# A change to a kernel

A Trainium2 kernel in Tile for eight cores. Each change is traced through the code before it is run; then its result is given, and at the end why.

## The inputs

From the reference program:

~~~python
D_MODEL = 2048
BATCH = 1
SEQ = 512
DEPTH = 1
D_MIX = D_MODEL
CHUNK = 128
SGU_GROUPS = 8
SGU_DIM = (D_MIX // 2) // SGU_GROUPS
SGU_WIDTH = SGU_GROUPS * SGU_DIM
HEAD_DIM = 64
N_Q_HEADS = (D_MIX // 2) // HEAD_DIM
N_KV_HEADS = 2
WINDOW = 128
ATTN_WIDTH = N_Q_HEADS * HEAD_DIM
KV_WIDTH = N_KV_HEADS * HEAD_DIM
IN_WIDTH = 2 * SGU_WIDTH + ATTN_WIDTH + 2 * KV_WIDTH
PEER_HEADS = 8
N_KEYS = 128
N_EXPERTS = N_KEYS * N_KEYS
PEER_TOPK = 16
D_QUERY = 256
EXPERT_BLOCK = 128
EPS = 1e-6
kernel_name = "hybrid_gmlp_swa_sink_peer_block"
_first_inputs = setup_float32
_narrow_inputs = setup_float32
_drawn_inputs = setup_float32
def setup_float32(seed: int = 0) -> dict:
    key = jax.random.key(0)
    ks = jax.random.split(key, 16)
    L = DEPTH
    def nrm(k, shape, scale):
        return jax.random.normal(k, shape, jnp.float32) * scale
    return {
        "x": nrm(ks[0], (BATCH, SEQ, D_MODEL), 1.0),
        "norm1_g": 1.0 + nrm(ks[1], (L, D_MODEL), 0.01),
        "w_in": nrm(ks[2], (L, D_MODEL, IN_WIDTH), D_MODEL ** -0.5),
        "sgu_ln_g": 1.0 + nrm(ks[3], (L, SGU_GROUPS, SGU_DIM), 0.01),
        "sgu_ln_b": nrm(ks[4], (L, SGU_GROUPS, SGU_DIM), 0.01),
        "w_spatial": nrm(ks[5], (L, SGU_GROUPS, CHUNK, CHUNK), CHUNK ** -0.5),
        "b_spatial": 1.0 + nrm(ks[6], (L, SGU_GROUPS, CHUNK), 0.01),
        "attn_sinks": nrm(ks[7], (L, N_Q_HEADS), 0.5),
        "w_out": nrm(ks[8], (L, D_MIX, D_MODEL), D_MIX ** -0.5),
        "norm2_g": 1.0 + nrm(ks[9], (L, D_MODEL), 0.01),
        "w_query": nrm(ks[10], (L, D_MODEL, PEER_HEADS * D_QUERY), D_MODEL ** -0.5),
        "sub_keys": nrm(ks[11], (L, 2, N_KEYS, D_QUERY // 2), (D_QUERY // 2) ** -0.5),
        "expert_down": nrm(ks[12], (L, N_EXPERTS, D_MODEL), D_MODEL ** -0.5),
        "expert_up": nrm(ks[13], (L, N_EXPERTS, D_MODEL), PEER_HEADS ** -0.5),
        "norm_f_g": 1.0 + nrm(ks[14], (D_MODEL,), 0.01),
    }
def setup_float32(seed=0):
    import zlib
    import numpy as np
    out = dict(_first_inputs(seed))
    spreads = {}
    factors = {}
    for name, (base, spread) in spreads.items():
        noise = np.random.default_rng([zlib.crc32(name.encode()), seed]).standard_normal(out[name].shape)
        drawn = base * np.exp(spread * noise) if base else spread * noise
        out[name] = __import__('jax').numpy.asarray(drawn.astype(out[name].dtype))
    for name, factor in factors.items():
        out[name] = (out[name] * factor).astype(out[name].dtype)
    return out
def setup_float32(seed=0):
    out = dict(_narrow_inputs(seed))
    wider = {'norm1_g': 4.32,
     'sgu_ln_g': 7.29,
     'sgu_ln_b': 7.58,
     'b_spatial': 5.83,
     'attn_sinks': 11.51,
     'norm2_g': 3.79,
     'norm_f_g': 6.27}
    for name, times in wider.items():
        mean = out[name].mean()
        out[name] = (mean + times * (out[name] - mean)).astype(out[name].dtype)
    return out
def setup_float32(seed=0):
    import zlib
    import numpy as np
    out = dict(_drawn_inputs(seed))
    spreads = {}
    factors = {}
    for name, (base, spread) in spreads.items():
        noise = np.random.default_rng([zlib.crc32(name.encode()), seed]).standard_normal(out[name].shape)
        drawn = base * np.exp(spread * noise) if base else spread * noise
        out[name] = __import__('jax').numpy.asarray(drawn.astype(out[name].dtype))
    for name, factor in factors.items():
        out[name] = (out[name] * factor).astype(out[name].dtype)
    return out
def setup_inputs():
    return {k: jnp.asarray(v).astype(jnp.bfloat16) for k, v in setup_float32(0).items()}
~~~

## The kernel

This version passes the check below. Parts that the changes do not touch are left out, as marked.

~~~python
from contextlib import ExitStack
import concourse.bass as bass
import concourse.tile as tile
from concourse import mybir
BF = mybir.dt.bfloat16
F32 = mybir.dt.float32
U32 = mybir.dt.uint32
ALU = mybir.AluOpType
ACTF = mybir.ActivationFunctionType
AX = mybir.AxisListType
ALL = ("core_a", "core_b", "hbm")
GROUPS = [list(range(8))]
# ... lines 13 to 29 left out
def kernel(tc, ins, outs):
# ... lines 31 to 35 left out
    wq_d = ins["w_query"][0]
    down_d = ins["expert_down"][0]
    up_d = ins["expert_up"][0]
    pid = nc.sync.partition_id()
    es = ExitStack()
    with es:
# ... lines 42 to 44 left out
        P = es.enter_context(tc.sbuf_pool(name="persist", bufs=1))
        PS = es.enter_context(tc.psum_pool(name="ps", bufs=1))
        def pg(shape=(128, 512), dt=F32, name="pg"):
            return PS.tile(list(shape), dt, name=name, tag="g", bufs=4)
        def pt(shape=(128, 1024), dt=BF, name="pt"):
            return PS.tile(list(shape), dt, name=name, tag="t", bufs=2)
        def pd(shape=(128, 1024), dt=BF, name="pd"):
            return PS.tile(list(shape), dt, name=name, tag="d", bufs=2)
        ident = P.tile([128, 128], BF, name="ident")
        blk1 = P.tile([128, 128], BF, name="blk1")
        half = P.tile([128, 1], F32, name="half")
        dT = [P.tile([128, 16, 128], BF, name=f"dT{i}") for i in range(16)]
        h2T = P.tile([128, 2, 8, 2, 256], BF, name="h2T")
# ... lines 58 to 61 left out
        rbc2 = P.tile([128, 512], BF, name="rbc2")
# ... lines 63 to 65 left out
        A = p1.enter_context(tc.sbuf_pool(name="p1", bufs=1))
# ... lines 67 to 70 left out
        snk = A.tile([128, 2], BF, name="snk")
# ... lines 72 to 75 left out
        wq = A.tile([128, 16, 256], BF, name="wq")
        dns = []
        def load_dn():
# ... lines 79 to 83 left out
            src = down_d[128 * i:128 * (i + 1), :]
            if i in ON_PE:
                nc.sync.dma_start(out=dn, in_=src)
            else:
                for e in range(4):
                    nc.sync.dma_start(out=dn[:, 512 * e:512 * (e + 1)],
# ... lines 90 to 96 stand in the diff
            return i, hf, tp
        def dp_ev(st, eng="a"):
            i, hf, tp = st
            dst = dT[i][:, 8 * hf:8 * hf + 8, :].rearrange("p k e -> p (k e)")
            if eng == "a":
                nc.scalar.copy(dst, tp[:])
            else:
                nc.vector.tensor_copy(dst, tp[:])
        def dpv(i, hf):
            v = dns[i].rearrange("p (e b k) -> p k e b", e=4, k=16)
            nc.vector.transpose(dT[i][:, 8 * hf:8 * hf + 8, :].rearrange("p k (e a) -> p k e a", e=4),
                                v[:, 8 * hf:8 * hf + 8])
        onef = A.tile([128, 128], F32, name="onef")
        oneb = A.tile([128, 128], BF, name="oneb")
# ... lines 111 to 115 left out
        g1T = A.tile([128, 16], F32, name="g1T")
        ss = A.tile([128, 4], F32, name="ss")
        rstd = A.tile([128, 4], F32, name="rstd")
        dg = A.tile([128, 4, 128], BF, name="dg")
        rbc1 = A.tile([128, 512], F32, name="rbc1")
        g2T = A.tile([128, 2], F32, name="g2T")
        wspT = A.tile([128, 128], BF, name="wspT")
        snf = A.tile([128, 2], F32, name="snf")
        vk = A.tile([128, 4, 192], BF, name="vk")
        vg = A.tile([128, 4, 128], BF, name="vg")
        qT = A.tile([128, 512], BF, name="qT")
        ut = A.tile([128, 512], BF, name="ut")
# ... lines 128 to 132 left out
        bst = A.tile([128, 4, 6], F32, name="bst")
        mv = A.tile([128, 4, 2], F32, name="mv")
        rs = A.tile([128, 4], F32, name="rs")
        vn = A.tile([128, 4, 128], BF, name="vn")
        aT = A.tile([128, 512], BF, name="aT")
# ... lines 138 to 144 left out
        dflat = [t[:].rearrange("p k e -> p (k e)") for t in dT]
        xs = [dflat[12 + T] for T in range(4)]
        wi = [dflat[8 + c].rearrange("p (k c) -> p k c", k=4) for c in range(4)]
        junk = dflat[5]
        xT = A0.tile([128, 16, 512], BF, name="xT")
        w_v = w_in.rearrange("(k p) c -> p k c", p=128)
# ... lines 151 to 173 stand in the diff
        nc.gpsimd.affine_select(out=ident[:], in_=ident[:], compare_op=ALU.is_equal, fill=0.0,
                                base=0, pattern=[[-1, 128]], channel_multiplier=1)
        nc.gpsimd.dma_start(out=wsp[:], in_=ins["w_spatial"][0, 0])
        nc.gpsimd.dma_start(out=g2s[:], in_=ins["norm2_g"][:])
        nc.gpsimd.dma_start(out=bsp[:], in_=ins["b_spatial"][0])
        nc.gpsimd.dma_start(out=snk[:], in_=ins["attn_sinks"][:].to_broadcast([128, 2]))
        nc.gpsimd.memset(onef[:], 1.0)
        nc.gpsimd.memset(half[:], -0.5)
        nc.gpsimd.memset(oneb[:], 1.0)
# ... lines 183 to 196 left out
        gfl = ins["norm_f_g"].rearrange("(c n) -> c n", c=8).unsqueeze(1).to_broadcast([8, 16, 256])
        def rsqrt(dst, src, scale):
            nc.gpsimd.tensor_scalar(out=dst, in0=src, scalar1=scale, scalar2=EPS, op0=ALU.mult, op1=ALU.add)
            nc.gpsimd.tensor_tensor(out=dst, in0=dst, in1=half[:, 0:1].to_broadcast([128, dst.shape[-1]]), op=ALU.pow)
        def keep_warm(n, warm=None):
            if warm is None:
                warm = pd((128, 512), F32, name="warm")
            for _ in range(n):
                nc.tensor.matmul(warm[:], zero[:, 0:128], zero[:], start=True, stop=True)
        keep_warm(10)
        smp = pt(name="smp")
        nc.tensor.transpose(smp[:, 0:16], gsm[:], ident[0:16, 0:16])
        nc.vector.tensor_copy(g1T[:], smp[:, 0:16])
# ... lines 210 to 213 left out
        cc = C1.enter_context(tc.collective(replica_groups=GROUPS, sems=8,
                                            shared_outs=[t[:] for t in aTf + bTf + sq8] + [h2T[:]]))
        bT = A0.tile([128, 512], BF, name="bT")
        scr = A0.tile([1, 8], BF, name="scr")
        def after(ap):
            nc.sync.dma_start(out=scr[:], in_=ap)
        def xpose(T):
            for hf in range(2):
                tp = pt() if hf == 0 else pd()
                for k in range(8):
                    kk = hf * 8 + k
                    nc.tensor.transpose(tp[:, 128 * k:128 * (k + 1)], xs[T][:, 128 * kk:128 * (kk + 1)], ident[:])
                dst = xT[:, hf * 8:hf * 8 + 8, 128 * T:128 * (T + 1)]
                src = tp[:].rearrange("p (k t) -> p k t", k=8)
                if hf == 0:
                    nc.vector.tensor_copy(dst, src)
                else:
# ... lines 231 to 321 stand in the diff
                nc.vector.bn_aggr(out=mv[:, T, :], in_=bst[:, T, :])
            rsqrt(rs[:, 2 * p:2 * p + 2], mv[:, 2 * p:2 * p + 2, 1], 1.0)
        def ln_apply(p):
            for T in (2 * p, 2 * p + 1):
                nc.gpsimd.tensor_scalar(out=vn[:, T, :], in0=vg[:, T, :], scalar1=mv[:, T, 0:1], scalar2=rs[:, T:T + 1],
                                        op0=ALU.subtract, op1=ALU.mult)
        def keys(p):
            cs = slice(256 * p, 256 * p + 256)
            tk = pt((128, 256), name="tk")
            for b in range(2):
                nc.tensor.transpose(tk[:, 128 * b:128 * (b + 1)], vk[:, 2 * p + b, 64:192], ident[:])
            nc.vector.tensor_copy(kz[0][0:64, cs], tk[0:64, :])
            nc.vector.tensor_copy(kz[1][64:128, cs], tk[64:128, :])
# ... lines 335 to 341 stand in the diff
                    T = 2 * p + b
                    lo = 128 if T == 0 else 0
                    nc.tensor.matmul(sc[:, b, lo:256], qT[:, 128 * T:128 * (T + 1)],
                                     kz[h][:, 128 * T - 128 + lo:128 * T + 128], start=False, stop=(b == 1))
        def maxes(p):
            for h in range(2):
# ... lines 348 to 361 stand in the diff
        def exps(p):
            for h in range(2):
                for b in range(2):
                    T = 2 * p + b
                    nc.scalar.activation(out=pb[p][:, h, b, :], in_=scs[p, h][:, b, :], func=ACTF.Exp,
                                         scale=rstd8[:, T:T + 1], bias=nmx[:, p, h, b:b + 1],
                                         accum_out=den[:, p, h, b:b + 1])
                if h == 0:
                    nc.scalar.activation(out=esk[:, p], in_=esk[:, p], func=ACTF.Exp)
        sps = {}
        def gated_mix(p):
            sp = sps[p] = pt((128, 256), F32, name="sp")
            for b in range(2):
                nc.tensor.matmul(sp[:, 128 * b:128 * (b + 1)], vn[:, 2 * p + b, :], wspT[:], start=(b == 0), stop=(b == 1))
        def gated_out(p):
            cs = slice(256 * p, 256 * p + 256)
            nc.vector.scalar_tensor_tensor(out=at[:, cs].rearrange("p (b t) -> p b t", b=2),
                                           in0=sps[p][:].rearrange("p (b t) -> p b t", b=2), scalar=gT[:],
                                           in1=Cb[:].unsqueeze(1).to_broadcast([128, 2, 128]), op0=ALU.mult, op1=ALU.add)
        def gated_mul(p):
            cs = slice(256 * p, 256 * p + 256)
            nc.vector.tensor_tensor(out=aT[:, cs], in0=at[:, cs], in1=uT[:, cs], op=ALU.mult)
        def gated_send(p):
            ia = cc.remote_dma_broadcast_einops(aTf[p][:], aT[:, 256 * p:256 * p + 256], remote_sem=cc.sems[p],
                                                repeat="R p x -> S p R x")
            cc.wait_inc(cc.sems[p], ia, acquire=[aTf[p][:]])
        tpps, pTs, obs = {}, {}, {}
        def norm_add(p, h):
            nc.vector.tensor_tensor(out=den[:, p, h], in0=den[:, p, h], in1=esk[:, p, h], op=ALU.add)
        def norm_rec(p, h):
            nc.vector.reciprocal(den[:, p, h], den[:, p, h])
        def att_norm(p, h):
            if h == 0:
                tpps[p] = pt((128, 2, 2, 2, 128), name="tpp")
            for b in range(2):
                nc.vector.tensor_scalar(out=pb[p][:, h, b, :], in0=pb[p][:, h, b, :], scalar1=den[:, p, h, b:b + 1],
                                        scalar2=None, op0=ALU.mult)
                for s in range(2):
# ... lines 400 to 406 stand in the diff
        def att_out(p, h):
            if h == 0:
                obs[p] = pt((128, 256), F32, name="ob")
            for b in range(2):
                T = 2 * p + b
                ss_ = [1] if T == 0 else [0, 1]
                for s in ss_:
                    nc.tensor.matmul(obs[p][64 * h:64 * h + 64, 128 * b:128 * (b + 1)], vk[:, T - 1 + s, 0:64],
                                     pTs[p, h][:, b, s, :], start=(s == ss_[0]), stop=(s == 1))
        def att_send(p):
            cs = slice(256 * p, 256 * (p + 1))
# ... lines 418 to 429 stand in the diff
        nc.tensor.transpose(smq[:, 4:5], lng[0:1, 0, :], ident[0:1, 0:1])
# ... lines 431 to 488 stand in the diff
            for d in range(2):
                for b in range(2):
                    nc.tensor.matmul(xps[p][d][:, 128 * b:128 * (b + 1)], xo[:, 2 * p + b, d:256:2], ident[:],
                                     start=(b == 0), stop=False)
        def x_part(p, z, d, last=False):
            for k in range(8):
                nc.tensor.matmul(xps[p][d][:], wo[:, 8 * z + k, d:256:2], (aTf, bTf)[z][p][:, k, :],
                                 start=False, stop=(last and k == 7))
        def x_evac(p):
            cs = slice(256 * p, 256 * (p + 1))
            nc.vector.tensor_scalar(out=h2l[p][:, 0, :], in0=xps[p][0][:], scalar1=g2T[:, 0:1], scalar2=None, op0=ALU.mult)
            nc.scalar.activation(out=h2l[p][:, 1, :], in_=xps[p][1][:], func=ACTF.Copy, scale=g2T[:, 1:2])
            ih = cc.remote_dma_broadcast_einops(h2T[:, p].rearrange("p c d x -> p (c d x)"),
                                                h2l[p][:].rearrange("p d x -> p (d x)"),
                                                remote_sem=cc.sems[4 + p], repeat="R (i c) x -> S (R i) (c x)",
                                                sizes=dict(i=16, c=8))
            cc.wait_inc(cc.sems[4 + p], ih, acquire=[h2T[:, p]])
            for d in range(2):
                nc.scalar.activation(out=x2q[p][:, d, :], in_=xps[p][d][:], func=ACTF.Square)
            for d in range(2):
                nc.scalar.copy(xr[:, d, cs], xps[p][d][:])
        def x_sq(p):
            ssp = pt((1, 256), F32, name="ssp")
            for d in range(2):
                nc.tensor.matmul(ssp[:], oneb[:, 0:1], x2q[p][:, d, :], start=(d == 0), stop=(d == 1))
            nc.vector.tensor_copy(ssr[p][:], ssp[:])
            isq = cc.remote_dma_broadcast_einops(sq8[p][:], ssr[p][:], remote_sem=cc.sems[6 + p], repeat="R p x -> S (R p) x")
            cc.wait_inc(cc.sems[6 + p], isq, acquire=[sq8[p][:]])
        def x_trans(T):
            xtp = pt((128, 256), name="xtp")
            for d in range(2):
                nc.tensor.transpose(xtp[:, 128 * d:128 * (d + 1)], xr[:, d, 128 * T:128 * (T + 1)], ident[:])
            nc.scalar.copy(xt[:, T, :].rearrange("p (m d) -> p d m", d=2), xtp[:].rearrange("p (d m) -> p d m", d=2))
        qps = []
        def q_part(p, k0, k1):
            if k0 == 0:
                qps.append(pg((128, 2, 256), name="qp"))
            for kk in range(k0, k1):
                for s in range(2):
                    nc.tensor.matmul(qps[p][:, s, :], wq[:, kk, 128 * s:128 * (s + 1)], h2T[:, p, kk // 2, kk % 2, :],
                                     start=(kk == 0 and s == 0), stop=(kk == 15 and s == 1))
# ... lines 530 to 533 left out
        def r2_col(p):
            r2p = pt((128, 2), F32, name="r2p")
            for b in range(2):
                nc.tensor.matmul(r2p[:, b:b + 1], sq8[p][:, 128 * b:128 * (b + 1)], oneb[0:8, 0:1], start=True, stop=True)
            nc.scalar.activation(out=r2c[p][:], in_=r2p[:], func=ACTF.Sqrt, scale=1.0 / 2048, bias=epsa[:])
            nc.vector.reciprocal(r2c[p][:], r2c[p][:])
            for b in range(2):
                nc.vector.tensor_scalar(out=dg2[p][:, b, :], in0=ident[:], scalar1=r2c[p][:, b:b + 1], scalar2=None, op0=ALU.mult)
        def r2_row(p):
            rb2 = pt((128, 256), F32, name="rb2")
            nc.tensor.matmul(rb2[:], oneb[:], dg2[p][:].rearrange("p a b -> p (a b)"), start=True, stop=True)
            nc.scalar.copy(rbc2[:, 256 * p:256 * p + 256], rb2[:])
        def q_evac(p):
            cs = slice(256 * p, 256 * p + 256)
            nc.vector.tensor_tensor(out=qTr[:, :, cs], in0=qps[p][:], in1=rbc2[:, cs].unsqueeze(1).to_broadcast([128, 2, 256]),
                                    op=ALU.mult)
        def h2_scale(p, c0=0, c1=8):
# ... lines 551 to 631 stand in the diff
        p0.close()
        p1.close()
        B = es.enter_context(tc.sbuf_pool(name="p2", bufs=1))
        gat = B.tile([128, 4, 16, 128], BF, name="gat")
        io_j = B.tile([128, 128], F32, name="io_j")
        iota = B.tile([128, 128, 8], BF, name="iota")
        nc.gpsimd.iota(io_j[:], pattern=[[1, 128]], base=0, channel_multiplier=0, allow_small_or_imprecise_dtypes=True)
        nc.gpsimd.tensor_copy(iota[:], io_j[:].unsqueeze(2).to_broadcast([128, 128, 8]))
# ... lines 640 to 651 left out
        def route_p(*qs):
            for q in qs:
                ptr = pt((128, 3, 16), name="ptr")
# ... lines 655 to 657 left out
                nc.scalar.copy(IJW[:], ptr[:])
        def route_o(q, tb):
# ... lines 660 to 663 left out
            def bc(c):
                return IJW[:, c, 8 * tb:8 * tb + 8].unsqueeze(1).to_broadcast([128, 128, 8])
            nc.vector.tensor_tensor(out=oA[:], in0=iota[:], in1=bc(0), op=ALU.is_equal)
            nc.vector.tensor_tensor(out=oB[:], in0=iota[:], in1=bc(1), op=ALU.is_equal)
            nc.vector.tensor_tensor(out=oA[:], in0=oA[:], in1=bc(2), op=ALU.mult)
        def route_g(q, tb):
# ... lines 670 to 673 left out
            for t4 in range(2):
                gp = pt((128, 512), F32, name="gp")
# ... lines 676 to 679 left out
                nc.scalar.copy(Gs[:, :, :, t0:t0 + 4].rearrange("p s i t -> p t (s i)"),
# ... lines 681 to 688 left out
        def route_s(*qs):
            for q in qs:
                rsp = pt((128, 256), F32, name="rsp")
                for s in range(2):
                    nc.tensor.matmul(rsp[:, 128 * s:128 * (s + 1)], qTr[:, s, 128 * q:128 * (q + 1)], skT[:, s, :],
                                     start=True, stop=True)
                nc.scalar.copy(ssb[:, q, :], rsp[:])
        def down_tile(i, dp, mid={}):
            for kk in range(16):
# ... lines 698 to 703 stand in the diff
            ixf = B.tile([128, 2, 16], BF, name="ixf", tag="ixf", bufs=2)
            for s in range(2):
                sv = ssb[:, q, 128 * s:128 * (s + 1)]
                wk = B.tile([128, 128], F32, name="wk", tag="wk", bufs=2)
# ... lines 708 to 721 left out
            nc.vector.tensor_tensor(out=cd[:], in0=v[:, 0, :].unsqueeze(2).to_broadcast([128, 16, 16]),
                                    in1=v[:, 1, :].unsqueeze(1).to_broadcast([128, 16, 16]), op=ALU.add)
# ... lines 724 to 738 left out
            nc.vector.tensor_scalar(out=nm[:], in0=tv[:, 0:1], scalar1=-1.0, scalar2=None, op0=ALU.mult)
            yield
            nc.scalar.activation(out=tv[:], in_=tv[:], func=ACTF.Exp, bias=nm[:], accum_out=zs[:])
# ... lines 742 to 752 left out
            for s in range(2):
                oh = B.tile([128, 16, 16], BF, name="oh", tag="oh", bufs=4)
                ohs_.append(oh)
                nc.vector.tensor_tensor(out=oh[:], in0=abf[:, s, :].unsqueeze(2).to_broadcast([128, 16, 16]),
                                        in1=io16.unsqueeze(1).to_broadcast([128, 16, 16]), op=ALU.is_equal)
                nc.gpsimd.tensor_tensor(out=oh[:], in0=oh[:], in1=ixf[:, s, :].unsqueeze(1).to_broadcast([128, 16, 16]),
                                        op=ALU.mult)
# ... lines 760 to 768 left out
            nc.vector.tensor_scalar(out=pk[:, 2, :], in0=tv[:], scalar1=zs[:], scalar2=None, op0=ALU.mult)
# ... lines 770 to 777 left out
        def expand(i):
            while len(dns) < min(16, i + 3):
                load_dn()
            dpv(i, 0)
            dpv(i, 1)
            load_up()
        up = [B.tile([128, 2048], BF, name=f"up{i}") for i in range(8)]
        up = [u[:] for u in up] + [dT[i][:].rearrange("p k e -> p (k e)") for i in range(8)]
# ... lines 786 to 791 left out
            nc.sync.dma_start(out=up[i], in_=up_d[128 * i:128 * (i + 1), :])
        def gate(q, i0, i1):
            gv = gat[:, q, i0:i1].rearrange("p i (r t) -> p i r t", r=8)
            nc.vector.tensor_tensor(out=gv, in0=gv, in1=Gr[q][:, :, i0:i1].rearrange("p r i t -> p i r t"), op=ALU.mult)
# ... lines 796 to 813 stand in the diff
        ev = [(topk, 0, 1, {10: (5,), 24: (6, 7)}), (expand, 8),
              (topk, 2, 3, {4: (9,), 9: (10,), 14: (11,), 20: (12,), 25: (13,)})]
        for e in ev:
            if e[0] is expand:
# ... lines 818 to 828 left out
        for i in range(2, 16):
            dp = pg(name="dpm")
# ... lines 831 to 837 left out
            down_tile(i, dp, {11: {8: lambda: route_p(0, 1)}, 13: {8: lambda: route_g(0, 0)}, 14: {8: lambda: route_g(0, 1)}, 15: {8: lambda: route_p(2, 3)}}.get(i, {}))
            nc.scalar.activation(out=gat[:, :, i, :], in_=dp[:].rearrange("p (q t) -> p q t", q=4), func=ACTF.Gelu)
# ... lines 840 to 849 left out
        def gemm_up(q, banks, ns, i0, i1):
            for i in range(i0, i1):
                for n in ns:
                    nc.tensor.matmul(banks[n][:], gat[:, q, i, :], up[i][:, 512 * n:512 * (n + 1)],
# ... lines 854 to 919 left out
~~~

## The check

Each version is built for the chip and then run in the instruction-level simulator with its race detector on. The run must end, and the outputs must be finite and agree with the reference within bounds. A version can fail by a data race, a semaphore race, a deadlock, NaN or inf, wrong values, a read of memory that it has not written, or a refusal by the build. The simulator fills memory that was never written with NaN and refuses most reads of bytes that still belong to an earlier tile. Tile gives a tile its slot at its first write; tiles of one tag take their slots in the order in which the code first writes them, while other ready work may be reordered; a deadlock over slots is found when the kernel is built.

## Change 1, to the kernel above

~~~diff
--- before.py
+++ after.py
@@ -90,7 +90,7 @@
                                       in_=src[32 * e:32 * (e + 1)].rearrange("a (g c) -> g a c", g=4))
             dns.append(dn)
         def dp_pe(i, hf):
-            tp = pd(name="dp")
+            tp = pt(name="dp")
             v = dns[i].rearrange("e (p k) -> e k p", k=16)
             for k in range(8):
                 nc.tensor.transpose(tp[:, 128 * k:128 * (k + 1)], v[:, 8 * hf + k], ident[:])
@@ -151,23 +151,39 @@
         nc.scalar.dma_start(out=gsm[:], in_=ins["norm1_g"][0].rearrange("(k p) -> k p", p=128))
         def load_x(T):
             nc.sync.dma_start(out=xs[T], in_=x[128 * T:128 * (T + 1), :])
+        def load_w(c, part):
+            ks = slice(4 * c, 4 * c + 4)
+            for o, n, src in (((256, 128, pid * 128 + 2048), (384, 64, (pid // 4) * 64 + 3072), (448, 64, (pid // 4) * 64 + 3200)),
+                              ((0, 128, pid * 128), (128, 128, pid * 128 + 1024)))[part]:
+                nc.sync.dma_start(out=wi[c][:, :, o:o + n], in_=w_v[:, ks, bass.ds(src, n)])
         load_x(0)
         load_x(1)
-        for c in range(4):
-            if c == 3:
-                load_x(2)
-            ks = slice(4 * c, 4 * c + 4)
-            for o, n, src in ((128, 128, pid * 128 + 1024), (256, 128, pid * 128 + 2048), (0, 128, pid * 128),
-                              (384, 64, (pid // 4) * 64 + 3072), (448, 64, (pid // 4) * 64 + 3200)):
-                nc.sync.dma_start(out=wi[c][:, :, o:o + n], in_=w_v[:, ks, bass.ds(src, n)])
+        load_w(0, 0)
+        load_w(1, 0)
+        load_x(2)
         load_x(3)
+        load_w(0, 1)
+        load_w(2, 0)
+        load_w(3, 0)
+        for c in (1, 2, 3):
+            load_w(c, 1)
         nc.sync.dma_start(out=lng[:, 0, :], in_=ins["sgu_ln_g"][0].to_broadcast([128, 128]))
         nc.sync.dma_start(out=lng[:, 1, :], in_=ins["sgu_ln_b"][0].to_broadcast([128, 128]))
         nc.sync.dma_start(out=sk[:], in_=ins["sub_keys"][0].rearrange("s k d -> k s d"))
         nc.sync.dma_start(out=wo[:], in_=w_out.rearrange("(k p) n -> p k n", p=128))
         nc.sync.dma_start(out=xo[:], in_=x[:, bass.ds(pid * 256, 256)].rearrange("(t p) n -> p t n", p=128))
         load_dn()
-        load_dn()
+        nc.sync.dma_start(out=wq[:], in_=wq_d.rearrange("(p k) c -> p k c", k=16))
+        def load_more():
+            after(bT[0:1, 256:264])
+            load_dn()
+            after(aT[0:1, 256:264])
+            load_dn()
+            after(h2l[0][0:1, 1, 0:8])
+            load_dn()
+            after(h2l[1][0:1, 1, 0:8])
+            for _ in range(4):
+                load_dn()
         zero = A.tile([128, 512], BF, name="zero")
         nc.vector.memset(zero[:], 0.0)
         nc.gpsimd.memset(ident[:], 1.0)
@@ -231,91 +247,90 @@
                     nc.scalar.copy(dst, src)
         def sumsq(T, c0=0):
             nc.scalar.activation(out=junk[:, c0:], in_=xs[T][:, c0:], func=ACTF.Square, accum_out=ss[:, T:T + 1])
-        def gain(c, k0=0, k1=4):
-            for k in range(k0, k1):
+        def gain(c, part, eng=nc.vector):
+            for k in range(4):
+                w = wi[c][:, k, 0:256] if part else wi[c][:, k, 256:512]
+                eng.tensor_scalar(out=w, in0=w, scalar1=g1T[:, 4 * c + k:4 * c + k + 1], scalar2=1.0, op0=ALU.mult, op1=ALU.mult)
+        za = [pg((128, 2, 256), name=f"za{p}") for p in range(2)]
+        zb = [pg((128, 2, 256), name=f"zb{p}") for p in range(2)]
+        def proj(c, p, part):
+            cs = slice(256 * p, 256 * p + 256)
+            acc = (za, zb)[part][p]
+            for k in range(4):
+                kk = 4 * c + k
                 w = wi[c][:, k, :]
-                nc.vector.tensor_scalar(out=w, in0=w, scalar1=g1T[:, 4 * c + k:4 * c + k + 1], scalar2=None, op0=ALU.mult)
-        qu, zn = [], []
-        for p in range(2):
-            qu.append(pg((128, 2, 256), name=f"qu{p}"))
-            zn.append(pg((128, 2, 256), name=f"zn{p}"))
-        def proj(c, p, k0=0, k1=4):
-            cs = slice(256 * p, 256 * p + 256)
-            for k in range(k0, k1):
-                kk = 4 * c + k
-                wk_ = wi[c][:, k, :]
-                wvk = wk_.rearrange("p (m z c) -> p m z c", m=2, z=2)
+                nc.tensor.matmul(acc[:, 0, :], w[:, 0:128] if part else w[:, 256:384], xT[:, kk, cs],
+                                 start=(kk == 0), stop=False)
                 for b in range(2):
                     T = 2 * p + b
-                    nc.tensor.matmul(zn[p][:, b, :], xT[:, kk, 128 * T:128 * (T + 1)], wvk[:, :, 1, :],
-                                     start=(kk == 0 and b == 0), stop=(kk == 15 and b == 1))
-                nc.tensor.matmul(qu[p][:, 0, :], wk_[:, 256:384], xT[:, kk, cs], start=(kk == 0), stop=False)
-                nc.tensor.matmul(qu[p][:, 1, :], wk_[:, 0:128], xT[:, kk, cs], start=False, stop=(kk == 15))
+                    nc.tensor.matmul(acc[:, 1, 128 * b:128 * b + 128], xT[:, kk, 128 * T:128 * (T + 1)],
+                                     w[:, 128:256] if part else w[:, 384:512], start=False, stop=(kk == 15 and b == 1))
         def rstds(p):
             h = slice(2 * p, 2 * p + 2)
             rsqrt(rstd[:, h], ss[:, h], 1.0 / 2048)
             nc.gpsimd.tensor_scalar(out=rstd8[:, h], in0=rstd[:, h], scalar1=0.125, scalar2=0.0, op0=ALU.mult, op1=ALU.add)
             nc.gpsimd.tensor_scalar(out=nrstd8[:, h], in0=rstd[:, h], scalar1=-0.125, scalar2=0.0, op0=ALU.mult, op1=ALU.add)
-        def rstd_row(p):
-            for T in (2 * p, 2 * p + 1):
+        def rstd_row():
+            for T in range(4):
                 nc.vector.tensor_scalar(out=dg[:, T, :], in0=ident[:], scalar1=rstd[:, T:T + 1], scalar2=None, op0=ALU.mult)
-            rbp = pt((128, 256), F32, name="rbp")
-            nc.tensor.matmul(rbp[:], oneb[:], dg[:, 2 * p:2 * p + 2, :].rearrange("p a b -> p (a b)"), start=True, stop=True)
-            nc.scalar.copy(rbc1[:, 256 * p:256 * p + 256], rbp[:])
+            rbp = pt((128, 512), F32, name="rbp")
+            nc.tensor.matmul(rbp[:], oneb[:], dg[:].rearrange("p a b -> p (a b)"), start=True, stop=True)
+            nc.scalar.copy(rbc1[:], rbp[:])
         dum = A.tile([128, 1], F32, name="dum")
-        def gelu_table():
-            nc.scalar.activation(out=dum[:], in_=half[:], func=ACTF.Gelu)
         xpose(0)
         xpose(1)
         sumsq(0)
         sumsq(1)
         rstds(0)
-        gain(0)
-        proj(0, 0)
-        gain(1)
-        proj(1, 0)
-        rstd_row(0)
-        gelu_table()
-        gain(2)
-        proj(2, 0)
+        gain(0, 0)
+        proj(0, 0, 0)
+        gain(1, 0)
+        proj(1, 0, 0)
         xpose(2)
+        xpose(3)
+        gain(0, 1, nc.gpsimd)
         sumsq(2)
-        gain(3)
-        proj(3, 0, 0, 2)
-        xpose(3)
-        proj(3, 0, 2, 4)
+        sumsq(3)
+        nc.scalar.activation(out=dum[:], in_=half[:], func=ACTF.Exp)
+        rstds(1)
+        gain(1, 1, nc.gpsimd)
+        proj(0, 1, 0)
+        proj(1, 1, 0)
+        gain(2, 0)
+        proj(2, 0, 0)
+        proj(2, 1, 0)
+        gain(3, 0)
+        proj(3, 0, 0)
+        proj(3, 1, 0)
         def params():
             nc.vector.tensor_copy(g2T[:], smq[:, 0:4:2])
             nc.vector.tensor_copy(gT[:], smq[:, 4:5])
             nc.vector.tensor_copy(wspT[:], smq[:, 128:256])
             nc.vector.tensor_copy(skT[:].rearrange("p a b -> p (a b)"), smq[:, 256:512])
-            nc.vector.tensor_scalar(out=snf[:], in0=snk[:], scalar1=-1.0, scalar2=None, op0=ALU.mult)
-        def z_keys(p, bs=(0, 1)):
-            for T in [2 * p + b for b in bs]:
+        def z_keys(p):
+            for b in range(2):
+                T = 2 * p + b
                 nc.vector.tensor_scalar(out=vk[:, T, 64:192].rearrange("p (r c) -> p r c", r=2),
-                                        in0=zn[p][:, T % 2, 128:192].unsqueeze(1).to_broadcast([128, 2, 64]),
+                                        in0=za[p][:, 1, 128 * b:128 * b + 64].unsqueeze(1).to_broadcast([128, 2, 64]),
                                         scalar1=rstd[:, T:T + 1], scalar2=None, op0=ALU.mult)
         def z_query(p):
             cs = slice(256 * p, 256 * p + 256)
-            if p == 0:
-                nc.vector.tensor_copy(qT[:, cs], qu[p][:, 0, :])
-            else:
-                nc.scalar.copy(qT[:, cs], qu[p][:, 0, :])
+            nc.scalar.copy(qT[:, cs], za[p][:, 0, :])
+        def z_values(p):
+            for b in range(2):
+                T = 2 * p + b
+                nc.scalar.activation(out=vk[:, T, 0:64], in_=za[p][:, 1, 128 * b + 64:128 * b + 128], func=ACTF.Copy,
+                                     scale=rstd[:, T:T + 1])
         def z_ut(p):
             cs = slice(256 * p, 256 * p + 256)
-            nc.vector.tensor_tensor(out=ut[:, cs], in0=qu[p][:, 1, :], in1=rbc1[:, cs], op=ALU.mult)
+            nc.vector.tensor_tensor(out=ut[:, cs], in0=zb[p][:, 0, :], in1=rbc1[:, cs], op=ALU.mult)
         def z_gelu(p):
-            for T in (2 * p, 2 * p + 1):
-                nc.scalar.activation(out=vg[:, T, :], in_=zn[p][:, T % 2, 0:128], func=ACTF.Gelu, scale=rstd[:, T:T + 1])
-            if p == 0:
-                z_values(p)
-                z_ut(p)
             cs = slice(256 * p, 256 * p + 256)
+            for b in range(2):
+                T = 2 * p + b
+                nc.scalar.activation(out=vg[:, T, :], in_=zb[p][:, 1, 128 * b:128 * b + 128], func=ACTF.Gelu,
+                                     scale=rstd[:, T:T + 1])
             nc.scalar.activation(out=uT[:, cs], in_=ut[:, cs], func=ACTF.Gelu)
-        def z_values(p):
-            for T in (2 * p, 2 * p + 1):
-                nc.scalar.activation(out=vk[:, T, 0:64], in_=zn[p][:, T % 2, 192:256], func=ACTF.Copy,
-                                     scale=rstd[:, T:T + 1])
         def ln_stats(p):
             for T in (2 * p, 2 * p + 1):
                 nc.vector.bn_stats(out=bst[:, T, :], in_=vg[:, T, :])
@@ -335,7 +350,7 @@
         scs = {}
         def scores(p):
             for h in range(2):
-                sc = scs[p, h] = pd((128, 2, 256), F32, name="sc")
+                sc = scs[p, h] = (pg if p else pd)((128, 2, 256), F32, name="sc")
                 mk = mask[:] if p == 0 else mask[:, 1, :].unsqueeze(1).to_broadcast([128, 2, 256])
                 nc.tensor.matmul(sc[:], ident[:], mk, start=True, stop=False)
                 for b in range(2):
@@ -348,14 +363,8 @@
                 nc.vector.tensor_reduce(out=mx[:, p, h, :], in_=scs[p, h][:], axis=AX.X, op=ALU.max)
             for b in range(2):
                 T = 2 * p + b
-                if p == 1:
-                    nc.vector.bn_stats(out=bst[:, T, :], in_=vg[:, T, :])
                 nc.vector.scalar_tensor_tensor(out=nmx[:, p, :, b], in0=mx[:, p, :, b], scalar=nrstd8[:, T:T + 1],
                                                in1=snf[:], op0=ALU.mult, op1=ALU.min)
-            if p == 1:
-                for T in (2, 3):
-                    nc.vector.bn_aggr(out=mv[:, T, :], in_=bst[:, T, :])
-                rsqrt(rs[:, 2:4], mv[:, 2:4, 1], 1.0)
             nc.vector.tensor_tensor(out=esk[:, p], in0=nmx[:, p], in1=snf[:].unsqueeze(2).to_broadcast([128, 2, 2]),
                                     op=ALU.subtract)
         pb = [A.tile([128, 2, 2, 256], BF, name=f"pb{p}") for p in range(2)]
@@ -400,7 +409,7 @@
                     nc.tensor.transpose(tpps[p][:, h, b, s, :], pb[p][:, h, b, 128 * s:128 * (s + 1)], ident[:])
         def att_evac(p, h):
             pT = pTs[p, h] = A.tile([128, 2, 2, 128], BF, name="pT", tag="pT", bufs=4)
-            if p == h == 1:
+            if h == 1:
                 nc.scalar.copy(pT[:], tpps[p][:, h])
             else:
                 nc.vector.tensor_copy(pT[:], tpps[p][:, h])
@@ -418,12 +427,49 @@
             nc.vector.tensor_copy(bT[:, cs], obs[p][:])
             ib = cc.remote_dma_broadcast_einops(bTf[p][:], bT[:, cs], remote_sem=cc.sems[2 + p], repeat="R p x -> S p R x")
             cc.wait_inc(cc.sems[2 + p], ib, acquire=[bTf[p][:]])
+        z_query(0)
         z_keys(0)
-        z_query(0)
-        z_gelu(0)
-        proj(0, 1, 0, 1)
+        z_values(0)
         keys(0)
-        proj(0, 1, 1, 2)
+        nc.vector.tensor_scalar(out=snf[:], in0=snk[:], scalar1=-1.0, scalar2=None, op0=ALU.mult)
+        z_query(1)
+        z_keys(1)
+        z_values(1)
+        proj(0, 0, 1)
+        scores(0)
+        rstd_row()
+        keys(1)
+        maxes(0)
+        exps(0)
+        proj(1, 0, 1)
+        scores(1)
+        gain(2, 1)
+        gain(3, 1)
+        maxes(1)
+        exps(1)
+        proj(2, 0, 1)
+        for h in range(2):
+            norm_add(0, h)
+        for h in range(2):
+            norm_rec(0, h)
+        proj(3, 0, 1)
+        att_norm(0, 0)
+        att_norm(0, 1)
+        proj(0, 1, 1)
+        att_evac(0, 0)
+        att_evac(0, 1)
+        z_ut(0)
+        proj(1, 1, 1)
+        att_out(0, 0)
+        att_out(0, 1)
+        att_send(0)
+        for h in range(2):
+            norm_add(1, h)
+        for h in range(2):
+            norm_rec(1, h)
+        proj(2, 1, 1)
+        att_norm(1, 0)
+        att_norm(1, 1)
         smq = pt(name="smq")
         for d in range(2):
             nc.tensor.transpose(smq[:, 2 * d:2 * d + 1], g2s[:].rearrange("o (p d) -> o d p", d=2)[:, d], ident[0:1, 0:1])
@@ -431,58 +477,30 @@
         nc.tensor.transpose(smq[:, 128:256], wsp[:], ident[:])
         nc.tensor.transpose(smq[:, 256:384], sk[:, 0, :], ident[:])
         nc.tensor.transpose(smq[:, 384:512], sk[:, 1, :], ident[:])
-        scores(0)
+        proj(3, 1, 1)
+        z_gelu(0)
+        att_evac(1, 0)
+        att_evac(1, 1)
+        att_out(1, 0)
+        att_out(1, 1)
+        att_send(1)
+        z_ut(1)
+        z_gelu(1)
         ln_stats(0)
+        ln_apply(0)
         params()
-        proj(0, 1, 2, 4)
         cps = pt((128, 128), F32, name="cps")
         nc.tensor.matmul(cps[:], lng[:, 1, :], wspT[:], start=True, stop=False)
         nc.tensor.matmul(cps[:], oneb[0:1, :], bsp[:], start=False, stop=True)
-        ln_apply(0)
-        maxes(0)
         nc.vector.tensor_copy(Cb[:], cps[:])
-        exps(0)
-        sumsq(3)
-        rstds(1)
-        gelu_table()
-        proj(1, 1)
-        gated_mix(0)
-        gated_out(0)
-        norm_add(0, 0)
-        gated_mul(0)
-        gated_send(0)
-        norm_rec(0, 0)
-        proj(2, 1, 0, 2)
-        att_norm(0, 0)
-        norm_add(0, 1)
-        norm_rec(0, 1)
-        proj(2, 1, 2, 3)
-        att_norm(0, 1)
-        att_evac(0, 0)
-        att_evac(0, 1)
-        proj(2, 1, 3, 4)
-        proj(3, 1, 0, 1)
-        att_out(0, 0)
-        att_out(0, 1)
-        att_send(0)
-        proj(3, 1, 1, 3)
-        rstd_row(1)
-        proj(3, 1, 3, 4)
-        z_keys(1)
-        z_query(1)
-        z_ut(1)
-        z_gelu(1)
-        z_values(1)
-        after(bT[0:1, 0:8])
-        nc.sync.dma_start(out=wq[:], in_=wq_d.rearrange("(p k) c -> p k c", k=16))
-        load_dn()
-        load_dn()
+        ln_stats(1)
+        ln_apply(1)
         h2l = [A0.tile([128, 2, 256], BF, name=f"h2l{p}") for p in range(2)]
         x2q = [A0.tile([128, 2, 256], BF, name=f"x2q{p}") for p in range(2)]
         ssr = [A0.tile([1, 256], BF, name=f"ssr{p}") for p in range(2)]
         xps = []
         def x_start(p, warm=0):
-            xps.append([pg((128, 256), name="xp") for _ in range(2)])
+            xps.append([(pg if p else pd)((128, 256), F32, name="xp") for _ in range(2)])
             for _ in range(warm):
                 for d in range(2):
                     nc.tensor.matmul(xps[p][d][:], zero[:, 0:128], zero[:, 0:256], start=True, stop=True)
@@ -551,81 +569,57 @@
             for c in range(c0, c1):
                 nc.vector.tensor_tensor(out=h2T[:, p, c], in0=h2T[:, p, c], op=ALU.mult,
                                         in1=rbc2[:, 256 * p:256 * p + 256].unsqueeze(1).to_broadcast([128, 2, 256]))
-        def down_half(dp, i, p):
-            for kk in range(16):
-                nc.tensor.matmul(dp[:, 256 * p:256 * p + 256], dT[i][:, kk, :], h2T[:, p, kk // 2, kk % 2, :],
-                                 start=(kk == 0), stop=(kk == 15))
         x_start(0)
-        keys(1)
-        x_part(0, 0, 0)
-        scores(1)
-        maxes(1)
-        ln_apply(1)
-        exps(1)
-        x_part(0, 0, 1)
+        x_part(0, 1, 0)
+        x_part(0, 1, 1)
+        gated_mix(0)
+        gated_out(0)
+        gated_mul(0)
+        gated_send(0)
+        d00 = dp_pe(0, 0)
+        dp_ev(d00)
         x_start(1)
-        x_part(0, 1, 0, True)
+        x_part(1, 1, 0)
         gated_mix(1)
-        norm_add(1, 0)
-        norm_rec(1, 0)
-        att_norm(1, 0)
-        x_part(0, 1, 1, True)
-        x_evac(0)
-        norm_add(1, 1)
-        norm_rec(1, 1)
-        att_norm(1, 1)
         gated_out(1)
         gated_mul(1)
         gated_send(1)
-        d00 = dp_pe(0, 0)
-        att_evac(1, 0)
-        att_evac(1, 1)
-        att_out(1, 0)
-        att_out(1, 1)
-        att_send(1)
+        x_part(0, 0, 0, True)
+        x_part(0, 0, 1, True)
+        x_evac(0)
+        x_part(1, 1, 1)
+        d01 = dp_pe(0, 1)
+        dp_ev(d01)
         x_sq(0)
-        d01 = dp_pe(0, 1)
-        dp_ev(d00)
-        dp_ev(d01)
         nc.vector.tensor_scalar(out=io_p[:], in0=io_p[:], scalar1=15, scalar2=None, op0=ALU.bitwise_and)
         nc.vector.tensor_copy(io_f[:], io_p[:])
         nc.vector.tensor_scalar(out=blk1[:], in0=io_f[:], scalar1=0.0, scalar2=None, op0=ALU.is_equal)
+        x_part(1, 0, 0, True)
+        x_part(1, 0, 1, True)
+        x_evac(1)
+        load_more()
+        d10 = dp_pe(1, 0)
+        x_sq(1)
+        dp_ev(d10)
         dpv(2, 0)
-        x_part(1, 0, 0)
-        x_part(1, 0, 1)
-        d10 = dp_pe(1, 0)
         d11 = dp_pe(1, 1)
-        q_part(0, 0, 6)
         r2_col(0)
-        dp_ev(d10)
         dp_ev(d11)
+        q_part(0, 0, 8)
+        r2_row(0)
         dpv(2, 1)
-        x_part(1, 1, 0, True)
-        x_part(1, 1, 1, True)
-        x_evac(1)
-        after(h2l[1][0:1, 1, 0:8])
-        load_dn()
-        load_dn()
-        load_dn()
-        r2_row(0)
-        q_part(0, 6, 16)
-        x_sq(1)
+        q_part(0, 8, 16)
+        q_evac(0)
+        r2_col(1)
         h2_scale(0)
-        q_evac(0)
+        q_part(1, 0, 8)
+        r2_row(1)
         dpv(3, 0)
-        dp0 = pg(name="dpm")
-        dp1 = pg(name="dpm")
-        down_half(dp0, 0, 0)
-        down_half(dp1, 1, 0)
-        q_part(1, 0, 8)
-        r2_col(1)
-        q_part(1, 8, 13)
-        r2_row(1)
-        q_part(1, 13, 16)
+        q_part(1, 8, 16)
+        q_evac(1)
         dpv(3, 1)
-        q_evac(1)
-        for _ in range(2):
-            load_dn()
+        dpv(4, 0)
+        dpv(4, 1)
         C1.close()
         order.close()
         nc.gpsimd.dma_start(out=gf[:], in_=gfl)
@@ -698,6 +692,11 @@
                 if kk in mid:
                     mid[kk]()
                 nc.tensor.matmul(dp[:], dT[i][:, kk, :], h2T[:, :, kk // 2, kk % 2, :], start=(kk == 0), stop=(kk == 15))
+        dp0 = pg(name="dpm")
+        down_tile(0, dp0, {4: lambda: route_s(0, 1), 12: lambda: route_s(2, 3)})
+        h2_scale(1)
+        nc.vector.tensor_tensor(out=dp0[:, 256:512], in0=dp0[:, 256:512], in1=rbc2[:, 256:512], op=ALU.mult)
+        nc.scalar.activation(out=gat[:, :, 0, :], in_=dp0[:].rearrange("p (q t) -> p q t", q=4), func=ACTF.Gelu)
         def topk(q):
             v = B.tile([128, 2, 16], F32, name="v", tag="v", bufs=2)
             ix = B.tile([128, 2, 16], U32, name="ix", tag="ix", bufs=2)
@@ -796,18 +795,9 @@
         def x_pair(a, b):
             x_trans(a)
             x_trans(b)
-        down_half(dp0, 0, 1)
-        h2_scale(1)
-        nc.vector.tensor_tensor(out=dp0[:, 256:512], in0=dp0[:, 256:512], in1=rbc2[:, 256:512], op=ALU.mult)
-        route_s(0, 1)
-        nc.scalar.activation(out=gat[:, :, 0, :], in_=dp0[:].rearrange("p (q t) -> p q t", q=4), func=ACTF.Gelu)
-        down_half(dp1, 1, 1)
-        nc.scalar.activation(out=gat[:, :, 1, :], in_=dp1[:].rearrange("p (q t) -> p q t", q=4), func=ACTF.Gelu)
-        x_pair(0, 1)
-        x_pair(2, 3)
-        route_s(2, 3)
-        dpv(4, 0)
-        dpv(4, 1)
+        dp = pg(name="dpm")
+        down_tile(1, dp, {4: lambda: x_pair(0, 1), 12: lambda: x_pair(2, 3)})
+        nc.scalar.activation(out=gat[:, :, 1, :], in_=dp[:].rearrange("p (q t) -> p q t", q=4), func=ACTF.Gelu)
         ix2 = cc.remote_dma_broadcast_einops(x2[:].rearrange("p q n -> p (q n)"), xt[:].rearrange("p q n -> p (q n)"),
                                              remote_sem=cc.sems[8], rearrange="R (S i) x -> S (R i) x", sizes=dict(i=16))
         cc.wait_inc(cc.sems[8], ix2, acquire=[x2[:]])
~~~

### Trace

1. The diff, hunk by hunk.
 - `dp_pe` takes tag `t` (2 bufs) instead of `d` (2 bufs).
 - Loads: `load_w(c, part)` splits the `wi` loads, `wq` moves early, one `load_dn` runs early and `load_more` loads seven more.
 - Projection: `qu`/`zn` become `za`/`zb` (tag `g`, 4 bufs), and `gain` is split, partly onto GpSimd. `rstd_row` handles four tiles in one [128,512] F32 bank, and the `z_*` readers are re-indexed.
 - `scores(1)` uses `pg`. `maxes` loses its bn work. `att_evac` uses ScalarE for both h==1.
 - The main sequence puts attention before the gated part; `x_start(0)` uses `pd` and `x_start(1)` uses `pg`.
 - `down_half` is gone; `down_tile(0)` and `down_tile(1)` run later with `route_s` and `x_pair` in `mid`.

2. Does the new column layout agree between load, gain, matmul and reader? Part 0 fills 256:384 (source `pid*128+2048`, query), 384:448 (3072, keys) and 448:512 (3200, values). Part 1 fills 0:128 (u) and 128:256 (1024). The old view `(m z c)` at z=1 selected 128:256 and 384:512, so `zn` held gate values in 0:128, keys in 128:192 and values in 192:256. Now `za[:,1,128b:128b+128]` takes `w[:, 384:512]`; `z_keys` reads its first 64 columns and `z_values` the next 64. `zb[:,0]` is u and `zb[:,1]` feeds `vg`. The indices agree.

3. Is each weight scaled exactly once, before its matmul? Part 0: `gain(0,0)`, `gain(1,0)`, `gain(2,0)` and `gain(3,0)` each precede the matching `proj`. Part 1: c=0,1 on GpSimd before `proj(0,0,1)`, and c=2,3 on VectorE before `proj(2,0,1)`. That is eight calls with no repeats. The GpSimd operands `wi` and `g1T` are both in SBUF, so the rule that GpSimd cannot reach PSUM is not touched; `ln_apply` already uses pointer scalars there.

4. Accumulation flags. For kk=0 the first matmul, `acc[:, 0, :]` with `start=(kk == 0)`, has M=128. By the Trainium skill's PSUM page it clears the written bits of the whole bank in all four quadrants. The two `acc[:, 1, ...]` matmuls then find clear bits and overwrite; at kk=1 all three add, and likewise at kk=15, where b=1 carries the stop. Each tile is 2x256 fp32 = 2 KiB, one bank. Per accumulator the c order is 0,1,2,3: za0 by `proj(c,0,0)`, za1 by `proj(c,1,0)`, then zb0 and zb1. No second start enters an open bank.

5. Tag `g` by first write: za0, za1, zb0, sc(1,0), sc(1,1), zb1, xp1 twice, qp0, qp1, dp0, dp. The first four fill the slots. sc(1,1) needs za0, whose readers `z_query(0)`, `z_keys(0)` and `z_values(0)` are all earlier. zb1 needs za1, whose readers also precede `scores(1)`. The tiles `xps[1]` need two of sc(1,*), zb0 and zb1; `exps(1)`, `z_ut` and `z_gelu` have been written by then. qp and dpm come after those, and `x_evac(1)` precedes `q_part(0, 0, 8)`. No wait points forward.

6. Tag `d`: warm, four xpose halves, sc(0,0), sc(0,1), then `xps[0]` twice. `exps(0)` frees the scores long before `x_start(0)`. Both slots then stay held until `x_evac(0)`. Could d00 want one in between? It is written before that evacuation, and `tp = pt(name="dp")` is the line that removes the collision.

7. Tag `t`: smp, xpose halves, tk0, rbp, tk1, tpp0, ob0, tpp1, smq, ob1, cps, sp0, d00, sp1, d01, ssp0, d10, ssp1, d11, r2p, rb2.
 - tpp1 needs tpp0, freed by `att_evac(0, 1)`. smq needs ob0, freed by the copy in `att_send(0)`.
 - ob1 is the tight one: smq stays until `params()`, which follows. tpp1 is released by `att_evac(1, 0)` and `att_evac(1, 1)`, written just before `att_out(1, 0)`.
 - cps uses ob1's slot after `att_send(1)`; sp0 uses smq's.
 - d11 and r2p take the slots of d10 and ssp1, whose readers `dp_ev(d10)` and the copy in `x_sq(1)` precede d11, and rb2 follows `dp_ev(d11)`. No cycle.

8. Moved reads. `snf` is now written before `maxes(0)`. `wspT`, `gT` and `skT` come from `params()`, before cps and `gated_mix(0)`; `Cb` before `gated_out(0)`. `rbc1` is whole before `z_ut(0)`, since `rstds(1)` precedes `rstd_row()`. With the bn work gone from `maxes`, `ln_stats(1)` supplies `mv` and `rs` before `ln_apply(1)`. `keys(1)` precedes `scores(1)`, which reads `kz` from column 128. `att_out(1)` reads `vk` for T=1..3, all written by both `z_values`.

9. `load_more` is called after `x_evac(1)`, so `bT`, `aT` and `h2l` exist. Each `after` source is [1,8], matching `scr`. The call raises `dns` to eight entries, so `dp_pe(1,*)` and `dpv(2..4)` have sources; `expand` fills the rest. The buffer count of `dn` is in left-out lines. If dn5 must wait for dn1's release, the readers in `dp_pe(1,*)` need only dn1 and a `t` slot, and nothing later on the sync queue. The printed lines show no cycle.

10. Output projection. `x_start` starts each bank; then z=1 parts run, then z=0 with `last=True`, for both p and both d. Every z is added once, and `x_evac` follows the stop. Remote sends go out as att 0, att 1, gated 0, gated 1, each emitted before the first local use of what peers send on that semaphore. Every core runs the same order on distinct semaphores, so no core waits for something that a peer holds back. The collective's own ordering lines are left out.

11. Normalisation. `q_part(0,*)` finishes before `h2_scale(0)`, and `q_evac` multiplies by `rbc2`. `down_tile(0)` sees scaled columns for p=0 and raw ones for p=1; then `dp0[:, 256:512]` is multiplied by `rbc2[:, 256:512]`. `h2_scale(1)` lands after those reads and after `q_part(1)`, so `down_tile(1)` sees scaled data. Each factor is applied once. That multiply has one PSUM input and one SBUF input, which is legal for VectorE.

12. `route_s` in `mid` needs `qTr` (both `q_evac` calls are done) and `skT`; its `rsp` tiles rotate on `t` with a ScalarE copy each. `x_pair` is defined before `down_tile(1)`, and `xr` is filled by both evacuations. Printed lines no longer use `down_half`, `dp1`, `qu` or `zn`.

13. No fault was found. The riskiest new access is ob1 taking a `t` slot while smq is still held; `att_evac(1, 1)` ahead of `att_out(1, 0)` closes it. The remaining doubt lies in the hidden `dn` slot count and the collective's order. The forecast is a pass.

Verdict before the run: it passes the check (chance of passing: 80 in 100).

### Result

The version passed the check.

## Why change 1 passed

A near version read memory that it had not written, or went out of bounds:

~~~text
concourse.bass_interp.WorkerFailure: Worker process crashed during simulation: 1 (exit code 1), 2 (exit code 1), 3 (exit code 1), 4 (exit code 1), 5 (exit code 1), 6 (exit code 1), 7 (exit code 1), 8 (exit code 1)
Worker 1 raised RuntimeError: Attempt to read data for sbuf tensor dT4_113 (id: 13) accessed memory that's uninitialized
(The other workers' errors are in this exception's `raised`, and on stderr.)
~~~

From that version to this one:

~~~diff
--- before.py
+++ after.py
@@ -619,4 +619,6 @@
         q_evac(1)
         dpv(3, 1)
+        dpv(4, 0)
+        dpv(4, 1)
         C1.close()
         order.close()
~~~

The easiest break is `dT[4]`. `for i in range(2, 16)` calls `down_tile(i, dp, ...)`, whose matmul takes `dT[i][:, kk, :]`, so the trip with `i` = 4 needs both halves, 0:8 and 8:16, of `dT[4]` filled beforehand.

The printed writers do not overlap: `dp_ev` fills `dT[0]` and `dT[1]`, `dpv(2, ...)` and `dpv(3, ...)` the next two, and the `ev` table names 5 to 13 without 4. `dT[4]` also lies outside the tiles borrowed at the start (`junk` is `dflat[5]`, `wi` and `xs` are 8 to 15), so nothing printed writes it early. In the kernel before the change `dpv(4, 0)` and `dpv(4, 1)` stood after `route_s(2, 3)`. Change 1 removes that block and adds both calls right after `dpv(3, 1)`; their source `dns[4]` is there because `load_more` brings `dns` to eight.

The near version differs only by lacking those two lines, and worker 1 stops with `dT4_113` "uninitialized". The reader is likely `down_tile(4, ...)`; the message does not name the instruction. The deciding rule is the checker's, as the check and the message state it: memory never written may as a rule not be read. A chip was not run.

The trace in hindsight. The forecast was right, but the decisive risk was passed over. Step 1 omits that `dpv(4, 0)` and `dpv(4, 1)` leave the removed block and return earlier. Step 9 comes nearest, noting that `dpv(2..4)` have sources, yet never asks who writes `dT[4]` before `down_tile(4)`. Step 13 names the `t` slot of ob1 as the riskiest access instead.

Steps 9 and 10 rested on left-out lines for the `dn` slot count and the collective's order; the pass settles the first at the build and the second for the simulator only.

To carry over. When a change deletes a block and re-adds some of its calls elsewhere, list every tile the deleted calls wrote, here `dT[4]` among them, and find its new writer ahead of the first loop trip that reads it.
